# A change to a kernel

A Trainium2 kernel in raw Bass. Each change is traced through the code before it is run; then its result is given, and at the end why.

## The inputs

From the reference program:

~~~python
D_MODEL = 1024
BATCH = 1
SEQ = 256
DEPTH = 2
GRID_W = 64
CTX_LEN = 256
EPS = 1e-6
N_Q_HEADS = 8
N_KV_HEADS = 2
HEAD_DIM = 64
Q_PER_KV = N_Q_HEADS // N_KV_HEADS
ATTN_WIDTH = N_Q_HEADS * HEAD_DIM
KV_WIDTH = N_KV_HEADS * HEAD_DIM
Q_BLOCK = 128
ROPE_THETA = 10000.0
POOL_WINDOWS = (2, 4, 8, 16)
POOL_GROUP = 128
POOL_WIDTH = POOL_GROUP * len(POOL_WINDOWS)
SG_GROUPS = 4
SG_GROUP_WIDTH = 128
SG_CHUNK = 128
SG_WIDTH = SG_GROUPS * SG_GROUP_WIDTH
CONV_WIDTH = 512
CONV_K = 3
EVEN_IN = ATTN_WIDTH + 2 * KV_WIDTH + POOL_WIDTH
ODD_IN = 2 * SG_WIDTH + 3 * CONV_WIDTH
MIX_WIDTH = ATTN_WIDTH + POOL_WIDTH
N_GROUPS = 4
EXPERTS_PER_GROUP = 4
N_EXPERTS = N_GROUPS * EXPERTS_PER_GROUP
TOP_K = 2
D_EXPERT = 256
ROPE_THETA_2 = 500000.0
NEG_INF = -1e30
NORM_EPS = 1e-6
POS_OFFSET_MAX = 512
PARTIAL_ROT = HEAD_DIM // 4
N_BRANCH = 4
BRANCH_W = 4 * HEAD_DIM
D_FF = 4 * D_MODEL
MLA_HEADS = 4
MLA_NOPE = 64
MLA_ROPE = 32
MLA_V = 64
MLA_Q_LORA = 256
MLA_KV_LORA = 128
def setup_inputs(seed=0):
    out = dict(first_inputs(seed))
    for name, value in second_inputs(seed + 1).items():
        if name != "x":
            out[name + "_2"] = value
    return out
def setup_inputs(seed=0):
    import zlib
    import numpy as np
    out = dict(_drawn_inputs(seed))
    spreads = {}
    factors = {'q_gain': 6.211,
     'k_gain': 5.76,
     'sg_gain': 2.795,
     'router_g_b': 8.0,
     'router_e_b': 8.0,
     'norm1_g_2': 2.725,
     'mla_q_norm_g_2': 8.0,
     'mla_kv_norm_g_2': 8.0,
     'fox_f_bias_2': 3.177,
     'final_g_2': 2.725}
    for name, (base, spread) in spreads.items():
        noise = np.random.default_rng([zlib.crc32(name.encode()), seed]).standard_normal(out[name].shape)
        drawn = base * np.exp(spread * noise) if base else spread * noise
        out[name] = __import__('jax').numpy.asarray(drawn.astype(out[name].dtype))
    for name, factor in factors.items():
        out[name] = (out[name] * factor).astype(out[name].dtype)
    return out
~~~

## The kernel

This version passes the check below. Parts that the changes do not touch are left out, as marked.

~~~python
from contextlib import ExitStack
from itertools import chain
from concourse import mybir
from concourse.alu_op_type import AluOpType as ALU
F32 = mybir.dt.float32
I32 = mybir.dt.int32
ACT = mybir.ActivationFunctionType
AX = mybir.AxisListType.X
P = 128
EPS = 1e-6
NEG = -1e30
TWO_PI = 6.283185307179586
PIECE = 2048
NRAW = 4
NHL = 3
FIRST = 2
PE_PIECES = (4, 5, 6, 7)
VE_PIECES = (8, 9)
LATE = (10, 11)
F32R = mybir.dt.float32r
ZW = (312, 512, 512, 416, 512, 256)
CST = dict(ident=(0, 128), ones=(128, 128), tri=(256, 128), mask=(384, 256), cadd=(640, 30),
           cmul=(670, 30), ropc=(700, 128), rops=(828, 128), inv=(956, 28))
NCST = 984
COL = dict(n1a=(0, 16), n2a=(16, 16), n1b=(32, 16), n2b=(48, 16), modb=(64, 96), c=(160, 8),
           cc=(168, 8), ps=(176, 4), cw=(180, 12), sgw=(192, 512), plw=(704, 512),
           rw=(1216, 320), gq=(1536, 4), gkv=(1540, 2), pe=(1542, 128))
NCOL = 1670
ROW = dict(qkg=(0, 640), sgg=(640, 512), sgb=(1152, 512), rb=(1664, 40), fb=(1704, 8),
           fg=(1712, 1024), gb=(2736, 4096))
NROW = 6832
RKEEP = 1712
class Engine:
    def __init__(self, key, chained):
        self.key, self.chained, self.n, self.queue = key, chained, 0, []
    def do(self, fns, *after):
        fns = fns if isinstance(fns, list) else [fns]
        if self.chained and self.n:
            after = (*after, (self.key, self.n))
        self.n += 1
        self.queue.append((after, fns, self.key, 1))
        return (self.key, self.n)
    def dma(self, fn, key, count, *after):
        self.queue.append((after, [fn], key, 16))
        return (key, count)
def tokens(after):
    for t in after:
        if t is None:
            continue
        if callable(t):
            yield from tokens([t()])
        elif isinstance(t, (list, dict)):
            yield from tokens(list(t.values()) if isinstance(t, dict) else t)
        else:
            yield t
def replay(engine, unit, sems):
    seen = {}
    for after, fns, key, inc in engine.queue:
        need = {}
        for k, v in tokens(after):
            need[k] = max(need.get(k, 0), v)
        for k, v in need.items():
            if seen.get(k, 0) < v:
                unit.wait_ge(sems[k], v)
                seen[k] = v
# ... lines 66 to 70 left out
def build(nc, t_in, out, dbg=None):
    with ExitStack() as ctx:
        base = nc.sbuf_base + (-nc.sbuf_base) % 64
        arena = ctx.enter_context(nc.sbuf_tensor("arena", [P, 52500], F32))
        del arena
        where = [base]
        def at(name, off, *shape, dt=F32, parts=P):
            return nc.alloc_sbuf_tensor_at(name, [parts, *shape], dt, offset=off)
        def sb(name, *shape, dt=F32, parts=P):
            n = 1
            for d in shape:
                n *= d
            off = where[0]
            where[0] += 4 * n + (-4 * n) % 32
            return at(name, off, *shape, dt=dt, parts=parts)
        S = {}
# ... lines 87 to 97 left out
        S["x"] = sb("x", 2, 1024)
        S["xn"] = sb("xn", 2, 1024)
        S["s1"] = sb("s1", 1024)
        S["s2"] = sb("s2", 1024)
        S["grow"] = sb("grow", 2, 1024)
        S["acc"] = sb("acc", 2, 512)
        S["hT"] = sb("hT", 8, 256)
        S["raw"] = [sb(f"raw{i}", PIECE) for i in range(NRAW)]
# ... lines 106 to 128 left out
        S["ps"] = ctx.enter_context(nc.psum_tensor("ps", [P, 8, 512], F32))
        plan = emit(S, t_in, out, None, None)[0]
        _, engines, ndma = emit(S, t_in, out, plan, dbg)
        sems = {k: ctx.enter_context(nc.semaphore(f"s_{k}")) for k in
                ["pe", "ac", "ve", "po", "out", *[f"w{i}" for i in range(NRAW)],
                 *[f"d{i + 1}" for i in range(ndma)], *(["dbg"] if dbg else [])]}
        block = ctx.enter_context(nc.Block())
        @block.sync
        def _(e):
            replay(engines["sp"], e, sems)
            e.wait_ge(sems["out"], 32)
            if dbg:
                e.wait_ge(sems["dbg"], 16 * dbg.n)
        @block.tensor
        def _(e):
            replay(engines["pe"], e, sems)
        @block.scalar
        def _(e):
            replay(engines["ac"], e, sems)
        @block.vector
        def _(e):
            replay(engines["ve"], e, sems)
        @block.gpsimd
        def _(e):
            replay(engines["po"], e, sems)
def emit(S, t_in, out, plan, dbg):
    pe, ac, ve, po, sp = (Engine("pe", False), Engine("ac", True), Engine("ve", True),
                          Engine("po", True), Engine("sp", False))
    cst, col, row, mcol, sil, st, cadj, rt, lf, posi, tab16, x, xn, s1, s2, grow, acc, hT, z, big, ar, ps = (
        S[k] for k in ("cst", "col", "row", "mcol", "sil", "st", "cadj", "rt", "lf", "posi", "tab16", "x", "xn",
                       "s1", "s2", "grow", "acc", "hT", "z", "big", "ar", "ps"))
    H3, Y3 = (S["hTh"], S["hTl"]), (S["yTh"], S["yTl"])
    def C(name):
        a, n = CST[name]
        return cst[:, a:a + n]
    def K(name, a=0, n=None):
        b, m = COL[name]
        return col[:, b + a:b + (m if n is None else a + n)]
    def R(name, a=0, n=None):
        b, m = ROW[name]
        return row[:, b + a:b + (m if n is None else a + n)]
    bank_free = [[] for _ in range(8)]
    turn = dict(A=0, B=0)
    def take(pool):
        b = (0 if pool == "A" else 4) + turn[pool]
        turn[pool] = (turn[pool] + 1) % 4
        return b
    def take2():
        b = 0 if turn["A"] in (0, 3) else 2
        turn["A"] = (b + 2) % 4
        return b
    def mm(o, l, r, first, last):
        return lambda e: e.matmul(o, l, r, start=first, stop=last)
    def mm3(o, l, r, first, last):
        return [mm(o, l[0], r[0], first, False), mm(o, l[0], r[1], False, False), mm(o, l[1], r[0], False, last)]
    def tr(o, i, n=P):
        return lambda e: e.transpose(o, i, C("ident")[0:n, 0:n])
    def bc(ap, n, at=1):
        a = ap.unsqueeze(at)
        return a.broadcast_to([*a.shape[:at], n, *a.shape[at + 1:]])
    def TT(o, a, b, op):
        return lambda e: e.tensor_tensor(o, a, b, op)
    def TS(o, a, x1, x2, op0, op1=None):
        if op1 is None:
            return lambda e: e.tensor_scalar(o, a, x1, None, op0)
        return lambda e: e.tensor_scalar(o, a, x1, x2, op0, op1)
    def STT(o, a, s, b, op0, op1):
        return lambda e: e.scalar_tensor_tensor(out=o, in0=a, scalar=s, in1=b, op0=op0, op1=op1)
    def CP(o, a):
        return lambda e: e.tensor_copy(o, a)
    def AC(o, a, f=ACT.Copy, **kw):
        return lambda e: e.activation(o, a, f, **kw)
    def RED(o, i, op):
        return lambda e: e.tensor_reduce(o, i, AX, op)
    def ADDMAX(o, a, b, m):
        return lambda e: e.tensor_tensor_reduce(o, a, b, 1.0, -3e38, ALU.add, ALU.max, m)
    def RCP(o):
        return lambda e: e.reciprocal(o, o)
    def dump(name, ap, tok):
        if dbg is not None:
            dbg(name, ap, tok, sp)
    two = lambda a: a.rearrange("p (g n) -> p g n", g=2)
# ... lines 211 to 219 left out
    def chunk(n):
        if n not in chunks:
            c = chunks[n] = Chunk()
            c.free = c.pe = None
            c.ready = None
        return chunks[n]
    raw_no = {}
    def send_loads(upto):
        while state["dma"] < min(upto, len(noted) if plan is None else len(plan)):
# ... lines 229 to 241 left out
            c.landed = (f"w{r % NRAW}", 16 * (r // NRAW + 1))
            before = chunk(order[r - NRAW]) if r >= NRAW else None
            sp.dma(lambda e, c=c, src=src: e.dma_start(c.raw, src), *c.landed,
                   (lambda before=before: before.free) if before is not None else None)
    order = []
    def send_splits(n, most=NHL):
# ... lines 248 to 250 left out
        while state["split"] < len(items):
# ... lines 252 to 260 left out
            if m > n and r >= NRAW and chunk(order[r - NRAW]).free is None:
                break
            if not split and how is not None:
                if how[2] == 0 and acc_user(how[1] % 2) is None or accs == acc_limit[0] and m > n:
                    assert m > n
# ... lines 266 to 268 left out
            c = chunk(m)
            if not split:
                if how is not None:
                    c.free = [adaln_acc(c, *how)]
                continue
# ... lines 274 to 277 left out
            c.hi, c.lo = S["hi"][k][:, 0:w], S["lo"][k][:, 0:w]
            before = slot_user.get(k)
            slot_user[k] = c
            wait = (lambda before=before: before.pe) if before is not None else None
            th = ac.do(AC(c.hi, c.raw), c.landed, wait, hl_free[k])
            eng = po if how == "po" else ve
            tl = eng.do(TT(c.lo, c.raw, c.hi.bitcast(F32), ALU.subtract), th)
            c.ready = [th, tl]
            c.free = [th, tl]
    def load(src, parts=P, split=True, lo="ve"):
        noted.append((src, parts, split, lo if split else None))
        return loaded(split)
    def load_acc(src, how):
        noted.append((src, P, False, how))
        return loaded(False)
    def loaded(split):
        n = at_chunk[0]
        at_chunk[0] += 1
        send_loads(n + 1)
        send_splits(n)
        send_loads(n + 1 + NRAW)
        c = chunk(n)
        if not split:
            c.ready = [c.landed]
        return c
    def barrier():
        noted.append(None)
        assert state["split"] == at_chunk[0]
        at_chunk[0] += 1
        state["split"] = at_chunk[0]
        next_slot[0] = NHL - 1
        send_loads(at_chunk[0])
    def ahead(most):
        send_loads(at_chunk[0] + NRAW)
        send_splits(at_chunk[0], most)
    def used(c, t):
        c.pe = t
        if c.free is None or c.free_is_pe:
            c.free, c.free_is_pe = [t], True
    Chunk.free_is_pe = False
    ndma = 0
    def small(dst, src, *after):
        nonlocal ndma
        ndma += 1
        return sp.dma(lambda e: e.dma_start(dst, src), f"d{ndma}", 16, *after)
    zf = z[:, :, :].rearrange("p t n -> p (t n)")
    cx = zf[:, 0:2048].rearrange("p (t n) -> p t n", t=2)
    t_c = small(sil[:, :], t_in["colp"][:, 160:176])
    send_loads(2)
    t_cst = small(cst[:, :], t_in["cst"])
    send_loads(4)
    t_col = small(col[:, :], t_in["colp"])
    t_x = small(x[:, :, :], t_in["x"])
    t_cx = small(cx, t_in["ctx"])
    t = ac.do(AC(st[:, 0:16], sil[:, :], ACT.Exp, scale=-1.0), t_c)
    ve.do(TS(st[:, 0:16], st[:, 0:16], 1.0, None, ALU.add), t)
    ve.do(RCP(st[:, 0:16]))
    t_sil = ve.do(TT(sil[:, :], sil[:, :], st[:, 0:16], ALU.mult))
    acc_free = [None, None]
    acc_used, acc_last, acc_limit = {}, [None, None], [1]
    t_mcol, t_grow, t_gb = {}, {}, {}
    def acc_user(a):
        return acc_free[a] if acc_last[a] is None else acc_used.get(acc_last[a])
    def adaln_acc(c, l, piece, i, eng):
        a = piece % 2
        wv = kn(c.raw, 4)
        if i == 0:
            before, acc_last[a] = acc_user(a), (l, piece)
        if eng == "po":
            s = sil[:, 4 * i:4 * i + 4].unsqueeze(2).broadcast_to([P, 4, 512])
            po.do(TT(wv, wv, s, ALU.mult), c.landed, t_sil)
            po.do(TT(c.raw[:, 0:1024], c.raw[:, 0:1024], c.raw[:, 1024:2048], ALU.add))
            if i == 0:
                return po.do(TT(acc[:, a, :], wv[:, 0, :], wv[:, 1, :], ALU.add), before)
            po.do(TT(wv[:, 0, :], wv[:, 0, :], wv[:, 1, :], ALU.add))
            return po.do(TT(acc[:, a, :], acc[:, a, :], wv[:, 0, :], ALU.add))
        for k in range(4):
            s = sil[:, 4 * i + k:4 * i + k + 1]
            if i == k == 0:
                t = ve.do(TS(acc[:, a, :], wv[:, k, :], s, None, ALU.mult), c.landed, t_sil, before)
            else:
                t = ve.do(STT(acc[:, a, :], wv[:, k, :], s, acc[:, a, :], ALU.mult, ALU.add), c.landed)
        return t
    def part_of(piece):
        part, half = piece // 2, piece % 2
        return part, half, {0: 0, 1: 1, 3: 2, 4: 3}.get(part)
    def adaln_gate(l, piece, b, tp):
        part, half, _ = part_of(piece)
        g = 0 if part == 2 else 1
        dst = grow[:, g, 512 * half:512 * half + 512]
        tv = ve.do(TT(dst, dst, ps[:, b, :], ALU.add), tp, t_gb[(l, g)])
        bank_free[b] = [tv]
        t_grow[(l, g, half)] = tv
    def adaln_sum(l, piece, eng="ve"):
        part, half, j = part_of(piece)
        for i in range(2):
            c = load_acc(t_in["wmod"][l, piece, :, 2048 * i:2048 * i + 2048], (l, piece, i, eng))
        a, t = piece % 2, c.free
        def rest():
            b = take("B")
            if j is None:
                tp = pe.do([mm(ps[:, b, :], C("ones"), acc[:, a, :], True, True)], t, t_cst, bank_free[b])
                acc_used[(l, piece)] = tp
                adaln_gate(l, piece, b, tp)
            else:
                tp = pe.do([mm(ps[:, b, q:q + 1], acc[:, a, 128 * q:128 * q + 128], C("ones")[:, 0:1], True, True)
                            for q in range(4)], t, t_cst, bank_free[b])
                acc_used[(l, piece)] = tp
                m0 = 32 * l + 8 * j + 4 * half
                tv = ve.do(TT(mcol[:, m0:m0 + 4], ps[:, b, 0:4], K("modb", 48 * l + 8 * part + 4 * half, 4), ALU.add),
                           tp, t_col)
                bank_free[b] = [tv]
                t_mcol[(l, j)] = tv
        return rest
    def adaln_pe(l, piece, cdst=None):
        part, half, j = part_of(piece)
        sv = sil[:, :].rearrange("p (w k) -> p w k", w=2)
        b = take("B")
        for i in range(2):
            w = load(t_in["wmod"][l, piece, :, 2048 * i:2048 * i + 2048], split=False)
            wv = kn(w.raw, 4)
            fns = []
            for k in range(4):
                o = 4 * i + k
                if j is None:
                    fns.append(mm(ps[:, b, :], sil[:, o:o + 1].broadcast_to([P, P]), wv[:, k, :], o == 0, o == 7))
                else:
                    fns.append(mm(ps[0:2, b, :], sv[:, :, o], wv[:, k, :], o == 0, o == 7))
            tp = pe.do(fns, w.landed, t_sil, bank_free[b] if i == 0 else None)
            used(w, tp)
        a = piece % 2
        if j is not None:
            r2 = acc[0:2, a, :]
            ta = ac.do(AC(r2, ps[0:2, b, :]), tp, acc_free[a])
            bank_free[b] = [ta]
        def rest():
            if j is None:
                adaln_gate(l, piece, b, tp)
                return None
            b2 = take("B")
            acc_free[a] = pe.do([tr(ps[:, b2, 2 * q:2 * q + 2], r2[:, 128 * q:128 * q + 128], 2) for q in range(4)], ta,
                                t_cst, bank_free[b2])
            m0 = 32 * l + 8 * j + 4 * half
            bias = K("modb", 48 * l + 8 * part + 4 * half, 4)
            pv2 = ps[:, b2, 0:8].rearrange("p (q w) -> p q w", w=2)
            fns = [TT(mcol[:, m0:m0 + 4], pv2[:, :, 0], bias, ALU.add)]
            if cdst is not None:
                fns.append(TT(cdst, pv2[:, :, 1], bias, ALU.add))
            t_mcol[(l, j)] = t = ve.do(fns, acc_free[a], t_col)
            bank_free[b2] = [t]
            return t
        return rest
    def gate_bias(l, g, *free):
        n0 = 2736 + (2 * l + g) * 1024
        t_gb[(l, g)] = small(grow[:, g, :], t_in["rowp"][0:1, n0:n0 + 1024].broadcast_to([P, 1024]), *free)
    def rstd(dst, ss, inv_n, tmp, *after):
        ve.do(TS(ss, ss, inv_n, EPS, ALU.mult, ALU.add), *after)
        ve.do(TS(tmp.bitcast(I32), ss.bitcast(I32), 1, None, ALU.arith_shift_right))
        ve.do(TS(dst.bitcast(I32), tmp.bitcast(I32), -1.0, 1597463007.0, ALU.mult, ALU.add))
        for _ in range(3):
            ve.do(STT(tmp, dst, -0.5, dst, ALU.mult, ALU.mult))
            ve.do(TT(tmp, tmp, ss, ALU.mult))
            t = ve.do(STT(dst, tmp, 1.5, dst, ALU.add, ALU.mult))
        return t
    hT_free, xn_free, s1_free, s2_free = [], [], [], []
    def norm_stats(src, after, buf=s1, c0=0, *free):
        q = buf[:, 0:512]
        for h in range(2):
            for t in range(2):
                ta = ac.do(AC(q, src[:, t, 512 * h:512 * h + 512], ACT.Square,
                              accum_out=st[:, c0 + 2 * h + t:c0 + 2 * h + t + 1]),
                           after[2 * h + t] if isinstance(after, list) else after, *free)
        ss = st[:, c0:c0 + 2]
        ve.do(TT(ss, ss, st[:, c0 + 2:c0 + 4], ALU.add), ta)
        return st[:, c0 + 4:c0 + 6], rstd(st[:, c0 + 4:c0 + 6], ss, 1.0 / 1024, st[:, c0 + 6:c0 + 8])
    def norm_diag(src, after, buf=s1, c0=0, *free):
        r, t_r = norm_stats(src, after, buf, c0, *free)
        dg = buf[:, 512:768].rearrange("p (t n) -> p t n", t=2)
        return dg, ve.do([TS(dg[:, t, :], C("ident"), r[:, t:t + 1], None, ALU.mult) for t in range(2)], t_r, t_cst,
                         *free)
    def norm_T(src, diag, scale, shift, t_sc, f32, parts, *free):
        dg, t_d = diag
        res = {}
        for k in range(0, 8, 2):
            b = take("B")
# ... lines 463 to 477 left out
            ta = ac.do(AC(hi, f), tv, *free)
            tl = (po if k % 4 else ve).do(TT(lo, f, hi.bitcast(F32), ALU.subtract), ta, *free)
            res[k // 2] = [ta, tv, tl]
        s1_free[:] = [tp]
        return res
    def split_cols(f, parts, *after):
        th = ac.do(AC(parts[0], f), *after)
        tl = ve.do(TT(parts[1], f, parts[0].bitcast(F32), ALU.subtract), th, *after)
        return [th, tl]
    def pair(t, k):
        return t[k // 2] if isinstance(t, dict) else t
    def cond_scale(l, which, norm, dst):
        sc = mcol[:, 32 * l + 16 * which + 8:32 * l + 16 * which + 16]
        return ve.do(STT(dst, sc, 1.0, norm, ALU.add, ALU.mult), t_mcol[(l, 2 * which + 1)], t_col)
    def rows_of(src, wd, jobs, lo="ve", pool="B"):
        banks = [take(pool) for _ in jobs]
        for i in range(2):
# ... lines 495 to 503 left out
            used(w, toks[-1])
        return list(zip(banks, toks))
    def cols_of(src, hs, t_h, lo="ve"):
        w = load(src, lo=lo)
        wh, wl = kn(w.hi, 8), kn(w.lo, 8)
        b = take("B")
        for i in range(2):
            for k in range(8):
                tp = pe.do(mm3(ps[:, b, 256 * i:256 * i + 256], [q[:, k, 128 * i:128 * i + 128] for q in (wh, wl)],
                               [q[:, k, :] for q in hs], k == 0, k == 7), w.ready, pair(t_h, k), bank_free[b])
        used(w, tp)
        return b, tp
# ... lines 516 to 530 left out
    def weave(tasks, width, filler):
        live, tasks = [], list(tasks)
        while live or tasks:
            while tasks and len(live) < width:
                live.append(tasks.pop(0))
            for g in list(live):
                if next(g, "end") == "end":
                    live.remove(g)
                else:
                    filler()
    dgx = norm_diag(x, t_x, s1, 0, t_sil)
    dgc = norm_diag(cx, t_cx, s2, 32)
    ctx_pieces, before = [], None
    for piece in range(4):
        part, half = piece // 2, piece % 2
        rest = adaln_pe(0, piece, cadj[:, part, 4 * half:4 * half + 4])
        if before is not None:
            ctx_pieces.append(before())
        before = rest
    ctx_pieces.append(before())
    t_row = small(row[:, :], t_in["rowp"][0:1, 0:RKEEP].broadcast_to([P, RKEEP]))
    t_pos = small(posi[:, :], t_in["pos"])
    gate_bias(0, 0)
# ... lines 554 to 558 left out
                 zf[:, 2048:4096].rearrange("p (k n) -> p k n", k=8), Y3)
    tz = []
    r = rows_of(t_in["we_kv"], 256, [(H3, th, 0), (H3, th, 1), (Y3, thc, 0), (Y3, thc, 1)])
    for i, (b, tp) in enumerate(r):
        c0 = 512 if i < 2 else 1280
        tt = ve.do(CP(z[:, i % 2, c0:c0 + 256], ps[:, b, 0:256]), tp, thc, ("pe", pe.n))
        bank_free[b] = [tt]
    for t, (b, tp) in enumerate(rows_of(t_in["we_q"], 512, [(H3, th, 0), (H3, th, 1)])):
        tt = ve.do(CP(z[:, t, 0:512], ps[:, b, :]), tp)
        bank_free[b] = [tt]
    t_qk = tt
    for t, (b, tp) in enumerate(rows_of(t_in["we_p"], 512, [(H3, th, 0), (H3, th, 1)])):
        tt = ac.do(AC(z[:, t, 768:1280], ps[:, b, :]), tp)
        bank_free[b] = [tt]
        tz.append(tt)
    hT_free[:] = [tp]
    yT_free = [tp]
    barrier()
    t_hl = tp
    first = [adaln_pe(0, piece) for piece in PE_PIECES[:FIRST]]
    s1_free[:] = []
    for t in range(2):
        ve.do(TT(s1[:, 0:640], z[:, t, 0:640], z[:, t, 0:640], ALU.mult), s1_free[:], t_qk)
        ve.do(RED(st[:, 8 + 12 * t:18 + 12 * t], s1[:, 0:640].rearrange("p (h d) -> p h d", d=64), ALU.add))
        ve.do(TT(s1[:, 640:768], z[:, t, 1280:1408], z[:, t, 1280:1408], ALU.mult))
        t_r = ve.do(RED(st[:, 18 + 12 * t:20 + 12 * t], s1[:, 640:768].rearrange("p (h d) -> p h d", d=64), ALU.add))
    t_r = rstd(st[:, 32:56], st[:, 8:32], 1.0 / 64, st[:, 56:80], t_r)
    qT = big[:, 0:1024].rearrange("p (i n) -> p i n", i=4)
    kT = big[:, 1024:1536]
    for t in range(2):
        zq = z[:, t, 0:640].rearrange("p (h d) -> p h d", d=64)
        zc = z[:, t, 1280:1408].rearrange("p (h d) -> p h d", d=64)
        r = st[:, 32 + 12 * t:42 + 12 * t].unsqueeze(2).broadcast_to([P, 10, 64])
        rc = st[:, 42 + 12 * t:44 + 12 * t].unsqueeze(2).broadcast_to([P, 2, 64])
        ve.do(TT(zq, zq, r, ALU.mult), t_row)
        ve.do(TT(z[:, t, 0:640], z[:, t, 0:640], R("qkg"), ALU.mult))
        po.do(TT(zc, zc, rc, ALU.mult), t_r, t_row)
        t_kc = po.do(TT(z[:, t, 1280:1408], z[:, t, 1280:1408], R("qkg", 512, 128), ALU.mult))
        cosv, sinv = C("ropc")[:, 64 * t:64 * t + 64], C("rops")[:, 64 * t:64 * t + 64]
        z5 = z[:, t, 0:640].rearrange("p (h a b j) -> p h a b j", a=2, b=2, j=16)
        s5 = s2[:, 0:640].rearrange("p (h a b j) -> p h a b j", a=2, b=2, j=16)
        v4 = sinv.rearrange("p (a b j) -> p a b j", a=2, b=2)
        ve.do([TT(s1[:, 0:640].rearrange("p (h d) -> p h d", d=64), zq, bc(cosv, 10), ALU.mult)]
              + [TT(s5[:, :, a, q, :], z5[:, :, a, 1 - q, :], bc(v4[:, a, q, :], 10), ALU.mult)
                 for a in range(2) for q in range(2)])
        t_q = ve.do(TT(z[:, t, 0:640], s1[:, 0:640], s2[:, 0:640], ALU.add))
    s1_free[:], s2_free[:] = [], []
    for rest in first:
        rest()
    tq = []
    for i in (5, 4, 0, 1, 2, 3):
        b = take("B")
        c0 = 128 * i if i < 5 else 1280
        tp = pe.do([tr(ps[:, b, 128 * t:128 * t + 128], z[:, t, c0:c0 + 128]) for t in range(2)],
                   t_kc if i == 5 else t_q, bank_free[b])
        dst = qT[:, i, :] if i < 4 else (kT[:, 256:512] if i == 4 else kT[:, 0:256])
        t_ = ac.do(AC(dst, ps[:, b, 0:256]), tp, t_hl)
        bank_free[b] = [t_]
        tq.append(t_)
    pT = big[:, 1536:5632].rearrange("p (u k n) -> p u k n", u=4, k=4)
    pbuf = big[:, 5632:7680].rearrange("p (u n) -> p u n", u=4)
    pT_free, pb_free = [None] * 4, [None] * 4
    o_bank = {}
    yf = ar[:, 4096:6144].rearrange("p (k n) -> p k n", k=8)
    ty = {}
    def y_parts(k, t):
        ty[k // 2] = split_cols(yf[:, k:k + 2, :], [q[:, k:k + 2, :] for q in Y3], t, t_hl)
    vno = [0]
    def head(i, s):
        lo = 64 * s
        u = (2 * i + s) % 4
        for t in range(2):
            v = vno[0] % 4
            vno[0] += 1
            b = take("A")
            tp = pe.do([mm(ps[:, b, :], qT[lo:lo + 64, i, 128 * t:128 * t + 128], kT[lo:lo + 64, :], True, True)],
                       tq, bank_free[b])
            m, sm = st[:, 80 + v:81 + v], st[:, 84 + v:85 + v]
            ve.do(RED(m, ps[:, b, :], ALU.max), tp, pb_free[v])
            tv = ve.do(TS(m, m, -0.125, None, ALU.mult))
            ta = ac.do(AC(pbuf[:, v, :], ps[:, b, :], ACT.Exp, bias=m, scale=0.125, accum_out=sm), tv, pb_free[v])
            bank_free[b] = [ta]
            yield
            ve.do(RCP(sm), ta)
            tv = ve.do(TS(pbuf[:, v, :], pbuf[:, v, :], sm, None, ALU.mult))
            b = take("B")
            tp = pe.do([tr(ps[:, b, 128 * k:128 * k + 128], pbuf[:, v, 128 * k:128 * k + 128]) for k in range(4)],
                       tv, bank_free[b])
            pb_free[v] = tp
            t_p = ac.do(AC(pT[:, u, :, 128 * t:128 * t + 128], ps[:, b, :].rearrange("p (k n) -> p k n", k=4)), tp,
                        pT_free[u])
            bank_free[b] = [t_p]
            yield
        b = take("B")
        fns = []
        for k in range(4):
            vv = z[:, k % 2, 1408 + lo:1472 + lo] if k < 2 else z[:, k % 2, 640 + lo:704 + lo]
            fns.append(mm(ps[lo:lo + 64, b, 0:256], vv, pT[:, u, k, :], k == 0, k == 3))
        tp = pe.do(fns, t_p, bank_free[b])
        pT_free[u] = tp
        t_ = ve.do(CP(yf[lo:lo + 64, i, :], ps[lo:lo + 64, b, 0:256]), tp, t_hl)
        bank_free[b] = [t_]
        if i % 2 and s:
            y_parts(i - 1, t_)
    def pooling():
        w = load(t_in["pm"], split=False)
        pm = w.raw.rearrange("p (k g n) -> p k g n", k=2, g=4)
        ta = []
        for g in range(0, 4, 2):
            b = take("B")
            tp = pe.do([mm(ps[:, b, 256 * i:256 * i + 256], z[:, k, 768 + 128 * (g + i):896 + 128 * (g + i)],
                           pm[:, k, g + i, :], k == 0, k == 1) for i in range(2) for k in range(2)],
                       w.landed, tz, bank_free[b])
            used(w, tp)
            ta.append(ac.do(AC(s1[:, 256 * g:256 * g + 512], ps[:, b, :]), tp, t_q))
            bank_free[b] = [ta[-1]]
        yield
        for g in range(4):
            b = take("B")
            tp = pe.do([mm(ps[:, b, 0:256], K("plw", 128 * g, 128), s1[:, 256 * g:256 * g + 256], True, True)],
                       ta[g // 2], t_col, bank_free[b])
            tv = ve.do(TS(yf[:, 4 + g, :], ps[:, b, 0:256], K("ps", g, 1), None, ALU.mult), tp, t_hl)
            bank_free[b] = [tv]
            if g % 2:
                y_parts(3 + g, tv)
            yield
        s1_free[:] = [tp]
    def conditions():
        before = None
        for piece in VE_PIECES:
            rest = adaln_sum(0, piece, "po")
            for _ in range(5):
                yield
            if before is not None:
                before()
            before = rest
        yield
        before()
    for piece in PE_PIECES[FIRST:]:
        adaln_pe(0, piece)()
    def later():
        if next(cond, "end") == "end" and not ended:
            ended.append(1)
            barrier()
            ahead(1)
    cond, ended = conditions(), []
    weave([pooling(), *[head(i, s) for i in range(4) for s in range(2)]], 4, later)
    assert ended
    hl_free[0] = hl_free[1] = [("pe", pe.n)]
    hl_free[2] = [t_hl]
    tx, tp = out_proj(t_in["we_out"], Y3, ty, (0, 0))
    dump("x0", x, tx)
    gfree = tx[-1:]
    cT_free = []
    def router(l, t_h):
        L = rt[:, 0:40].rearrange("p (t n) -> p t n", t=2)
        b = take("B")
        rw = K("rw", 160 * l, 160).rearrange("p (k n) -> p k n", k=8)
        fns = []
        for t in range(2):
            fns += [mm(ps[:, b, 20 * t:20 * t + 20], hT[:, k, 128 * t:128 * t + 128], rw[:, k, :],
                       k == 0, k == 7) for k in range(8)]
        tp = pe.do(fns, t_h, t_col, bank_free[b])
        tv = ve.do(TT(L, ps[:, b, 0:40].rearrange("p (t n) -> p t n", t=2), bc(R("rb", 20 * l, 20), 2),
                      ALU.add), tp, t_row)
        bank_free[b] = [tv]
        G, E_ = L[:, :, 0:4], L[:, :, 4:20]
        gm, gs = rt[:, 40:42], rt[:, 42:44]
        m1, m2, d = rt[:, 44:46], rt[:, 46:48], rt[:, 48:50]
        w1, w2 = rt[:, 50:52], rt[:, 52:54]
        v3 = lambda a, n: rt[:, a:a + n].rearrange("p (t n) -> p t n", t=2)
        ge, gk, gc, em, k1, k2, cu, comb, pen = (v3(56, 8), v3(64, 8), v3(72, 8), v3(80, 32), v3(112, 32),
                                                 v3(144, 32), v3(176, 32), v3(208, 32), v3(240, 8))
        b3 = lambda a, n: a.unsqueeze(2).broadcast_to([P, 2, n])
        def first_only(k, c):
            ve.do([lambda e, t=t: e.tensor_tensor_scan(c[:, t, :], k[:, t, :], k[:, t, :], 0.0,
                                                       ALU.add, ALU.bypass) for t in range(2)])
            ve.do(STT(k, c, 1.0, k, ALU.is_equal, ALU.mult))
# ... lines 737 to 752 left out
        ta = ac.do(AC(d, d, ACT.Exp), tv)
# ... lines 754 to 759 left out
        def to_rows():
            b = take("B")
            tp = pe.do([tr(ps[0:16, b, 128 * t:128 * t + 128], comb[:, t, :]) for t in range(2)], tv, bank_free[b])
            t_ = ve.do(CP(tab16[:, :], ps[0:16, b, 0:256]), tp, cT_free[:])
            bank_free[b] = [t_]
            return t_
        return to_rows
    hidh, hidl, ex = S["hidh"], S["hidl"], S["ex"][:, :].rearrange("p (u n) -> p u n", u=4)
    def experts(l, t_h, extra):
        ex_free, hid_free, tps = [None, None], [None, None], [None, None]
        done = {}
        rests = []
        for e_ in range(18):
            if e_ < 16:
# ... lines 774 to 809 left out
            if e_ >= 2:
                q = e_ - 2
                w = load(t_in["wdn"][l, q // 2, :, 2048 * (q % 2):2048 * (q % 2) + 2048], lo="po")
                wh, wl = kn(w.hi, 2), kn(w.lo, 2)
                fns = []
# ... lines 815 to 826 left out
            if e_ in extra:
                if rests:
                    rests.pop(0)()
                rest = extra[e_]()
                if rest is not None:
                    rests.append(rest)
        for rest in rests:
            rest()
        hT_free[:] = [tp]
        cT_free[:] = [tp]
# ... lines 837 to 851 left out
    acc_limit[0] = 4
    extra = {e_: (lambda e_=e_: adaln_sum(1, e_ - 2)) for e_ in range(2, 12)}
    for piece in LATE:
        extra[piece + 2] = lambda piece=piece: adaln_sum(0, piece)
    kept = []
    for piece in (10, 11):
        extra[piece + 4] = lambda piece=piece: kept.append(adaln_sum(1, piece))
    tx = experts(0, th, extra)
    gate_bias(1, 1, tx[-1:])
    dump("x1", x, tx)
    t_sc = cond_scale(1, 0, K("n1a", 8, 8), cadj[:, 3, :])
    th = norm_T(x, norm_diag(x, tx, s1, 0, s1_free[:]), cadj[:, 3, :], mcol[:, 32:40], t_sc, hT, H3, hT_free[:])
    v_ = xn[:, :, :].rearrange("p t n -> p (t n)")[:, 0:1024].rearrange("p (t n) -> p t n", t=2)
    for t, (b, tp) in enumerate(rows_of(t_in["wo_v"], 512, [(H3, th, 0), (H3, th, 1)])):
        tv = ve.do(CP(v_[:, t, :], ps[:, b, :]), tp, xn_free[:])
        bank_free[b] = [tv]
        ve.do(TT(s1[:, 512 * t:512 * t + 512], v_[:, t, :], v_[:, t, :], ALU.mult), s1_free[:])
# ... lines 869 to 871 left out
    for t in range(2):
        zg = v_[:, t, :].rearrange("p (g c) -> p g c", g=4)
        ve.do(TT(zg, zg, st[:, 16 + 4 * t:20 + 4 * t].unsqueeze(2).broadcast_to([P, 4, 128]), ALU.mult))
        t_v = ve.do(TT(v_[:, t, :], v_[:, t, :], R("sgg"), ALU.mult), t_row)
    uT = zf[:, 0:1024].rearrange("p (g n) -> p g n", g=4)
    hxT = zf[:, 1024:2048].rearrange("p (g n) -> p g n", g=4)
# ... lines 878 to 882 left out
    for name, dst in (("wo_u", uT), ("wo_hx", hxT), ("wo_bg", bgT)):
# ... lines 884 to 887 left out
        if name == "wo_u":
            for rest in kept:
                rest()
            t_u = ta
        if name == "wo_hx":
            for g in range(4):
                b = take("B")
                tp = pe.do([mm(ps[:, b, 128 * t:128 * t + 128], v_[:, t, 128 * g:128 * g + 128],
                               K("sgw", 128 * g, 128), True, True) for t in range(2)], t_v, t_col, bank_free[b])
                s_ = s2[:, 256 * g:256 * g + 256]
                tv = ve.do(TT(s_.rearrange("p (t n) -> p t n", t=2), ps[:, b, 0:256].rearrange("p (t n) -> p t n", t=2),
# ... lines 899 to 901 left out
                if g % 2:
                    yt[g // 2] = split_cols(uT[:, g - 1:g + 1, :], [q[:, g - 1:g + 1, :] for q in Y3], tv)
            xn_free[:] = [tp]
    for j in range(2):
        b, tp = cols_of(t_in["wo_cg"][j], H3, th)
        tv = ve.do(TT(zT[:, 2 * j:2 * j + 2, 1:257], two(ps[:, b, :]), hxT[:, 2 * j:2 * j + 2, :], ALU.mult), tp, ta)
        bank_free[b] = [tv]
# ... lines 909 to 917 left out
    tx, tp = out_proj(t_in["wo_out"], Y3, yt, (1, 0))
# ... lines 919 to 921 left out
    T = [K("plw", 56 * i, 56) for i in range(6)]
# ... lines 923 to 931 left out
    PI = 3.1415925
# ... lines 933 to 944 left out
    def area(n):
        a = off[0]
        off[0] += n
        return ar[:, a:a + n]
# ... lines 949 to 959 left out
    cmpb = area(400)
    cmb = acc[:, :, :].rearrange("p a n -> p (a n)")
    oTs = S["oTs"][:, :].rearrange("p (n i m) -> p n i m", n=4, i=2)
    mzb = xn[:, :, :].rearrange("p t n -> p (t n)")
    mixf = mzb.rearrange("p (k n) -> p k n", k=8)
    dmask = K("sgw").rearrange("p (t n) -> p t n", t=2)
# ... lines 966 to 981 left out
    def layer2(l, tx):
        th = norm_T(x, norm_diag(x, tx, s1, 0, s1_free[:]), K("n1b", 8 * l, 8), None, t_col, hT, H3, hT_free[:])
        zo = [0]
        for wd in ZW:
            zo.append(zo[-1] + wd)
        tz = []
        for i, wd in enumerate(ZW):
            r = rows_of(t_in["wz"][l, :, 8 * zo[i]:8 * zo[i] + 8 * wd], wd, [(H3, th, 0), (H3, th, 1)],
                        lo="po" if i % 2 else "ve")
            for t, (b, tp) in enumerate(r):
                o, i_ = z[:, t, zo[i]:zo[i] + wd], ps[:, b, 0:wd]
# ... lines 993 to 1015 left out
        def lift():
            for i in range(4):
                while not lifts:
                    yield
                n = lifts.pop(0)
                w = load(t_in["wbr"][l, n], split=False)
                wv = w.raw.rearrange("p (k d) -> p k d", k=2)
                if i == 3:
                    assert n in (2, 3) and len(to) == 4
                    hl_free[2] = [("pe", pe.n)]
                    hl_free[0] = [("po", po.n), ("ve", ve.n)]
                    barrier()
                    ahead(2)
                for d in range(0, 8, 2):
# ... lines 1030 to 1039 left out
                    elif i < 3:
                        tsum[d] = (g2, po.do(TT(g2, g2, tsum[d][0], ALU.add), t, tsum[d][1]))
                    else:
                        mx = mixf[:, d:d + 2, :]
                        t = ve.do(TT(mx, g2, tsum[d][0], ALU.add), tsum[d][1], to[0], xn_free[:])
                        ts[d // 2] = split_cols(mx, [q[:, d:d + 2, :] for q in H3], t, ("pe", pe.n))
                    yield
        ts = {}
        def fillers():
            yield from gate_tiles()
            yield from lift()
        gen = fillers()
        def fill():
            next(gen, None)
        Z = lambda t, a, n: z[:, t, a:a + n]
        zr = z[:, :, 312:1080].rearrange("p t (h d) -> p t h d", d=64)
        zi = z[:, :, 0:288].rearrange("p t (h d) -> p t h d", d=32)
        SM = 288
        RQ, VV, ML, FQ, FV = 312, 1080, 1336, 1752, 2264
        tok = {}
        HB = lambda ap, h: ap[64 * (h % 2):64 * (h % 2) + 64]
        causal = lambda t, n: C("mask")[:, 256 - n:256]
        to = {}
        def indexer():
            t_i = rope(zi[:, :, :, 0:8], 4, 24, tz[0])
            b = take("B")
            tp = pe.do([tr(ps[:, b, 256 * i + 128 * t:256 * i + 128 * t + 128], Z(t, 128 * i, 128))
                        for i in range(2) for t in range(2)], t_i, bank_free[b])
            ta1 = ac.do(AC(mq[:, 0:2, :], ps[:, b, :].rearrange("p (i n) -> p i n", i=2)), tp, t_hl)
# ... lines 1069 to 1071 left out
            td = ve.do([CP(kd[:, t, :].rearrange("p (r d) -> p r d", r=4), bc(Z(t, 256, 32), 4)) for t in range(2)],
                       s2_free[:])
            tp = pe.do([tr(ps[:, b, 128 * t:128 * t + 128], kd[:, t, :]) for t in range(2)], td, bank_free[b])
            kiT = mq[:, 2, :]
            ta2 = ac.do(AC(kiT, ps[:, b, 0:256]), tp)
# ... lines 1077 to 1081 left out
            for t in (1, 0):
# ... lines 1083 to 1117 left out
                ve.do(TS(wk, wk, -2e38, NEG, ALU.is_gt, ALU.mult))
                tok["sel"] = ve.do(TT(dmask[:, t, 0:nk], wk, mk_, ALU.min), tok.get("dmfree"))
                yield
            s1_free[:] = []
            s2_free[:] = [tok["sel"]]
        def heads():
            tok["r"] = t_h = rope(zr[:, :, :, 0:16], 8, 16, tz[1], tz[2])
            for dst, c0 in ((nq[:, 0], 0), (nq[:, 1], 128), (dq[:, 0], 448), (dq[:, 1], 576)):
                b = take("B")
                tp = pe.do([tr(ps[:, b, 128 * t:128 * t + 128], Z(t, RQ + c0, 128)) for t in range(2)], t_h,
                           bank_free[b])
                ta = ac.do(AC(dst, ps[:, b, 0:256]), tp, t_hl)
                bank_free[b] = [ta]
            for i, c0 in enumerate((320, 384, 704)):
                b = take("B")
                k2 = mzb[:, 256 * i:256 * i + 256].rearrange("p (t n) -> p t n", t=2)
                td = po.do([CP(k2[:, t, :].rearrange("p (r d) -> p r d", r=2), bc(Z(t, RQ + c0, 64), 2))
                            for t in range(2)], t_h, xn_free[:])
                tp = pe.do([tr(ps[:, b, 128 * t:128 * t + 128], k2[:, t, :]) for t in range(2)], td, bank_free[b])
                tok["kk"] = ac.do(AC(kk[:, i], ps[:, b, 0:256]), tp, t_hl)
                bank_free[b] = [tok["kk"]]
            xn_free[:] = [tp]
            yield
        def compress():
            t_h = tok["r"]
            w2 = [load(t_in["wcmp"][l, :, 2048 * s:2048 * s + 2048], parts=64, split=False) for s in range(2)]
            b = take("B")
            tp = pe.do([tr(ps[0:64, b, 256 * s + 128 * t:256 * s + 128 * t + 128], Z(t, c0, 64))
                        for s, c0 in ((0, RQ + 256), (1, VV)) for t in range(2)], t_h, tz[2], bank_free[b])
            kcT = mzb[0:64, 1024:1536]
            t_ = ac.do(AC(kcT, ps[0:64, b, :]), tp, xn_free[:])
            bank_free[b] = [t_]
            G = pbs[1][0:64, 0:1024].rearrange("p (s m c) -> p s m c", s=2, m=32)
            fns = []
            for s in range(2):
                src = kcT[:, 256 * s:256 * s + 256]
                fns.append(CP(G[:, s, :, 15], K("pe", 64 * l + 32 * s, 32)[0:64, :]))
                for hh in range(2):
                    fns.append(CP(G[:, s, 16 * hh:16 * hh + 16, 0:15],
                                  src[:, 16 * hh:16 * hh + 240].rearrange("p (w m) -> p m w", m=16)))
            tv = po.do(fns, t_, pb_user[1], t_hl, t_col)
            yield
            kvc = cmpb[0:64, 0:32].rearrange("p (s c) -> p s c", s=2)
# ... lines 1161 to 1174 left out
            b = take("B")
            tp = pe.do([tr(ps[0:15, b, 0:64], kvc[:, 0, 0:15], 64), tr(ps[0:15, b, 64:128], kvc[:, 1, 0:15], 64)],
                       tv, bank_free[b])
            t_vc = ve.do([CP(kr[:, 0:64], ps[0:15, b, 0:64]), CP(kr[:, 64:128], ps[0:15, b, 0:64]),
# ... lines 1179 to 1185 left out
            b = take("B")
            tp = pe.do([tr(ps[:, b, 0:15], kr, 15)], t_vc, bank_free[b])
            t_kc = ve.do(CP(kct[:, 0:15], ps[:, b, 0:15]), tp)
            bank_free[b] = [t_kc]
            yield
            b = take2()
            pcp = cmpb[:, 256:376].rearrange("p (t h c) -> p t h c", t=2, h=4)
            tp = pe.do([mm(ps[:, b + h % 2, 32 * t + 16 * (h // 2):32 * t + 16 * (h // 2) + 15],
                           HB(nq, h)[:, h // 2, 128 * t:128 * t + 128], HB(kct, h)[:, 0:15], True, True)
                        for t in range(2) for h in range(4)], t_kc, tok["kk"], bank_free[b], bank_free[b + 1])
            ca, cm = C("cadd"), C("cmul")
            fns = []
# ... lines 1198 to 1219 left out
            for t in range(2):
                bb = take("B")
                tp = pe.do([tr(ps[0:15, bb, 128 * h:128 * h + 128], pcp[:, t, h, :]) for h in range(4)], tv,
                           bank_free[bb])
                tok["cmp"] = ac.do(AC(pcT[:, :, 128 * t:128 * t + 128],
# ... lines 1225 to 1227 left out
        def attend(name, q, k, scale, mask, gate, toks, slot, then=None):
            pT = pTs[slot]
            for t in range(2):
# ... lines 1231 to 1244 left out
                tv = ve.do(RCP(sm), ta)
                if gate is not None:
                    tv = ve.do(TT(sm, sm, gate[:, t, :], ALU.mult), tok["sg"])
                pap = pb[:, 0:4 * n].rearrange("p (h n) -> p h n", h=4)
                tv = po.do(TT(pap, pap, sm.unsqueeze(2).broadcast_to([P, 4, n]), ALU.mult), tv)
                yield
                for kt in range(t + 1):
                    bb = take("B")
                    tp = pe.do([tr(ps[:, bb, 128 * h:128 * h + 128], pap[:, h, 128 * kt:128 * kt + 128])
                                for h in range(4)], tv, bank_free[bb])
                    dst = pT[0][:, :, 128 * t:128 * t + 128] if kt == 0 else pT[1]
# ... lines 1256 to 1279 left out
        def pv(a, h, slot):
            return [(Z(0, a(h), 64), pTs[slot][0][:, h, :], 0), (Z(1, a(h), 64), pTs[slot][1][:, h, :], 128)]
# ... lines 1282 to 1334 left out
        def mla():
            mz = mzb.rearrange("p (t n) -> p t n", t=2)
            done = lambda: values(0, lambda h: [(mz[:, 0, 768 + 64 * h:832 + 64 * h], pTs[0][0][:, h, :], 0),
                                                (mz[:, 1, 768 + 64 * h:832 + 64 * h], pTs[0][1][:, h, :], 128)],
                                  tok["mla"], [0])
            yield from attend("mla", lambda h, t: mq[0:96, h, 128 * t:128 * t + 128], lambda h, n: mk[0:96, h, 0:n],
                              96 ** -0.5, causal, None, lambda: tok["mk"], 0, done)
# ... lines 1342 to 1388 left out
        def dsa():
            done = lambda: values(3, lambda h: pv(lambda h: VV + 192, h, 0), tok["dsa"], [0])
            yield from attend("dsa", dsa_q, kkh(2), 0.125, lambda t, n: dmask[:, t, 0:n], None,
                              lambda: [tok["kk"], tok["sel"]], 0, done)
        def nsa_sel():
            yield from attend("nsel", nsa_q, kkh(0), 0.125, causal, sgl[:, :, 4:8], lambda: tok["kk"], 0)
        def nsa_win():
            done = lambda: values(1, lambda h: [(tok["vct"], tok["pcT"][:, h, :], 0)]
                                  + pv(lambda h: VV + 64, h, 0) + pv(lambda h: VV + 128, h, 1),
                                  [tok["cmp"], tok["nsel"], tok["nwin"]], [0, 1])
            yield from attend("nwin", nsa_q, kkh(1), 0.125, causal, sgl[:, :, 8:12], lambda: tok["kk"], 1, done)
        pb_user, pT_user = [None, None], [None, None]
        for _ in heads():
# ... lines 1402 to 1405 left out
        for _ in gen:
# ... lines 1407 to 1412 left out
        tx, tp = out_proj(t_in["wout"][l], H3, ts, None, lo="po")
# ... lines 1414 to 1464 left out
    tx, _ = layer2(0, tx)
    tx, pt = layer2(1, tx)
    t_fg = small(grow[:, 0, :], t_in["rowp"][0:1, 1712:2736].broadcast_to([P, 1024]), *pt)
    r, t_r = norm_stats(x, tx, s1, 0, s1_free[:])
# ... lines 1469 to 1475 left out
    def put(name, v):
        a, n = CST[name]
        c[:, a:a + n] = v
# ... lines 1479 to 1501 left out
def layout(np, i):
    def rows(w, n):
        k, m = w.shape[-2] // P, w.shape[-1] // n
        lead = w.shape[:-2]
        w = w.reshape(*lead, k, P, m, n)
        r = len(lead)
        return np.ascontiguousarray(np.transpose(w, (*range(r), r + 2, r + 1, r, r + 3)).reshape(*lead, m, P, k * n))
    def cols(v):
        return v.reshape(-1, P).T
# ... lines 1511 to 1515 left out
    def put(name, v):
        b, n = COL[name]
        colp[:v.shape[0], b:b + n] = v
# ... lines 1519 to 1539 left out
    d["rowp"] = np.concatenate([np.tile(qg, 8), np.tile(kg, 2), a["sg_gain"].reshape(-1), a["sg_b"].reshape(-1),
# ... lines 1541 to 1587 left out
def kernel(**inputs):
# ... lines 1589 to 1593 left out
    t_in = {k: nc.dram_tensor(f"in_{k}", v.shape, mybir.dt.from_np(v.dtype), kind="ExternalInput").ap()
            for k, v in arrays.items()}
    out = nc.dram_tensor("out_x", (P, 2, 1024), F32, kind="ExternalOutput").ap()
# ... lines 1597 to 1601 left out
~~~

## The check

Each version is built for the chip and then run in the instruction-level simulator with its race detector on. The run must end, and the outputs must be finite and agree with the reference within bounds. A version can fail by a data race, a semaphore race, a deadlock, NaN or inf, wrong values, a read of memory that it has not written, or a refusal by the build. The simulator fills memory that was never written with NaN and refuses most reads of bytes that still belong to an earlier tile. The race detector takes semaphore waits and drains, with what follows from them, as order. Queue order serves between TensorE's matmuls and transposes, except in the row-tile case below; on another engine it does not order a compute instruction's write after an earlier compute instruction's read, whatever the distance. It also counts as data races, when nothing orders them, two engines on one PSUM bank and 32-partition quadrant, reads included; two matmuls from different row tiles of one tiling mode into one bank and quadrant; and two Pool instructions in which different Q7 cores both read or both write the same 16 partitions, the cores being counted from each operand's start partition. A wait on an engine's compute instruction covers its earlier compute instructions. Most reads of SBUF or PSUM bytes last written under another tensor's name are refused, padding included.

## Change 1, to the kernel above

~~~diff
--- before.py
+++ after.py
@@ -14,6 +14,7 @@
 NRAW = 4
 NHL = 3
 FIRST = 2
+WAIT = 26
 PE_PIECES = (4, 5, 6, 7)
 VE_PIECES = (8, 9)
 LATE = (10, 11)
@@ -333,11 +334,11 @@
     ve.do(TS(st[:, 0:16], st[:, 0:16], 1.0, None, ALU.add), t)
     ve.do(RCP(st[:, 0:16]))
     t_sil = ve.do(TT(sil[:, :], sil[:, :], st[:, 0:16], ALU.mult))
-    acc_free = [None, None]
+    r2_free = [None, None]
     acc_used, acc_last, acc_limit = {}, [None, None], [1]
     t_mcol, t_grow, t_gb = {}, {}, {}
     def acc_user(a):
-        return acc_free[a] if acc_last[a] is None else acc_used.get(acc_last[a])
+        return [] if acc_last[a] is None else acc_used.get(acc_last[a])
     def adaln_acc(c, l, piece, i, eng):
         a = piece % 2
         wv = kn(c.raw, 4)
@@ -407,15 +408,15 @@
             used(w, tp)
         a = piece % 2
         if j is not None:
-            r2 = acc[0:2, a, :]
-            ta = ac.do(AC(r2, ps[0:2, b, :]), tp, acc_free[a])
+            r2 = xn[0:2, a, 0:512]
+            ta = ac.do(AC(r2, ps[0:2, b, :]), tp, r2_free[a])
             bank_free[b] = [ta]
         def rest():
             if j is None:
                 adaln_gate(l, piece, b, tp)
                 return None
             b2 = take("B")
-            acc_free[a] = pe.do([tr(ps[:, b2, 2 * q:2 * q + 2], r2[:, 128 * q:128 * q + 128], 2) for q in range(4)], ta,
+            r2_free[a] = tr_ = pe.do([tr(ps[:, b2, 2 * q:2 * q + 2], r2[:, 128 * q:128 * q + 128], 2) for q in range(4)], ta,
                                 t_cst, bank_free[b2])
             m0 = 32 * l + 8 * j + 4 * half
             bias = K("modb", 48 * l + 8 * part + 4 * half, 4)
@@ -423,7 +424,7 @@
             fns = [TT(mcol[:, m0:m0 + 4], pv2[:, :, 0], bias, ALU.add)]
             if cdst is not None:
                 fns.append(TT(cdst, pv2[:, :, 1], bias, ALU.add))
-            t_mcol[(l, j)] = t = ve.do(fns, acc_free[a], t_col)
+            t_mcol[(l, j)] = t = ve.do(fns, tr_, t_col)
             bank_free[b2] = [t]
             return t
         return rest
@@ -592,8 +593,8 @@
         rc = st[:, 42 + 12 * t:44 + 12 * t].unsqueeze(2).broadcast_to([P, 2, 64])
         ve.do(TT(zq, zq, r, ALU.mult), t_row)
         ve.do(TT(z[:, t, 0:640], z[:, t, 0:640], R("qkg"), ALU.mult))
-        po.do(TT(zc, zc, rc, ALU.mult), t_r, t_row)
-        t_kc = po.do(TT(z[:, t, 1280:1408], z[:, t, 1280:1408], R("qkg", 512, 128), ALU.mult))
+        ve.do(TT(zc, zc, rc, ALU.mult))
+        ve.do(TT(z[:, t, 1280:1408], z[:, t, 1280:1408], R("qkg", 512, 128), ALU.mult))
         cosv, sinv = C("ropc")[:, 64 * t:64 * t + 64], C("rops")[:, 64 * t:64 * t + 64]
         z5 = z[:, t, 0:640].rearrange("p (h a b j) -> p h a b j", a=2, b=2, j=16)
         s5 = s2[:, 0:640].rearrange("p (h a b j) -> p h a b j", a=2, b=2, j=16)
@@ -610,7 +611,7 @@
         b = take("B")
         c0 = 128 * i if i < 5 else 1280
         tp = pe.do([tr(ps[:, b, 128 * t:128 * t + 128], z[:, t, c0:c0 + 128]) for t in range(2)],
-                   t_kc if i == 5 else t_q, bank_free[b])
+                   t_q, bank_free[b])
         dst = qT[:, i, :] if i < 4 else (kT[:, 256:512] if i == 4 else kT[:, 0:256])
         t_ = ac.do(AC(dst, ps[:, b, 0:256]), tp, t_hl)
         bank_free[b] = [t_]
@@ -684,18 +685,16 @@
             yield
         s1_free[:] = [tp]
     def conditions():
-        before = None
+        rests = []
+        xn_free[:] = list(r2_free)
         for piece in VE_PIECES:
-            rest = adaln_sum(0, piece, "po")
-            for _ in range(5):
-                yield
-            if before is not None:
-                before()
-            before = rest
-        yield
-        before()
-    for piece in PE_PIECES[FIRST:]:
-        adaln_pe(0, piece)()
+            rests.append(adaln_sum(0, piece, "po"))
+            yield
+        for _ in range(WAIT):
+            yield
+        for rest in rests:
+            rest()
+            yield
     def later():
         if next(cond, "end") == "end" and not ended:
             ended.append(1)
~~~

### Trace

1. The hunks, in the diff's order.
   - Hunk 1 adds `WAIT = 26`. `PE_PIECES = (4, 5, 6, 7)`, `FIRST = 2`, `VE_PIECES = (8, 9)` and `LATE = (10, 11)` stay.
   - Hunk 2 renames `acc_free` to `r2_free`. `acc_user(a)` returns `[]` while `acc_last[a]` is None.
   - Hunk 3 moves `r2` from `acc[0:2, a, :]` to `xn[0:2, a, 0:512]`, with its wait on `r2_free[a]`.
   - Hunk 4 makes the mcol add wait on `tr_`, the same transpose token.
   - Hunk 5 moves two multiplies on `z[:, t, 1280:1408]` from Pool to Vector and drops `t_kc`.
   - Hunk 6 makes the transpose for i = 5 wait on `t_q`.
   - Hunk 7 rewrites `conditions()`, sets `xn_free`, and deletes `for piece in PE_PIECES[FIRST:]: adaln_pe(0, piece)()`.

2. r2 in xn. Piece 0 has a = 0 and writes `xn[0:2, 0, 0:512]` after the matmul token `tp`. Its `rest()` transposes four 128-column slices after `ta` and stores the token in `r2_free[0]`. Piece 1 does the same with a = 1. Is piece 2's write ordered after piece 0's read? The loop calls `before()` for piece 0 while handling piece 1, so `r2_free[0]` is already set when piece 2's `adaln_pe` passes it to `ac.do`. Piece 3 finds `r2_free[1]` set while piece 2 is handled. Shape: source `ps[0:2, b, :]` has 512 columns and so does the destination. The transposes read two partitions from 0 with a 2 by 2 identity, which is legal. `norm_diag` uses s1 and s2, not xn, in this phase. This is closed by the `r2_free[a]` argument.

3. Later writers of xn. `conditions()` sets `xn_free[:] = list(r2_free)` on its first `next`, during weave, before `out_proj` is called. The list then holds the tokens of pieces 2 and 3. Whether `out_proj` uses xn and waits on `xn_free` is in lines left out. Later printed users (`v_`, `kcT`, `k2`) do pass `xn_free[:]`.

4. acc. Pieces 4 and 5 have part 2 and j None, so they never touch acc, and no PE piece now does. The first acc writes come from `adaln_acc` for piece 8 (a = 0) and piece 9 (a = 1), with `before` equal to `[]`, and no earlier access needs ordering. Does the `acc_user(...) is None` test in `send_splits` refuse piece 8? `[]` is not None, so it proceeds. Both sums may be open at once, since they use different halves. Piece 10 next wants a = 0; its load lies beyond the barrier in `later`, and both rests run before `conditions` ends, so `acc_used[(0, 8)]` is set. `acc_used.get` therefore yields a token. The `accs` count is partly left out and is not judged.

5. Filler count. `conditions()` now yields 2 + 26 + 2 = 30 times, so call 31 ends it. The weave supplies one call per yield: pooling yields 1 + 4 = 5, and each head yields 2 per t, 4 in all, times 8 heads = 32. The total is 37. Call 31 exists, so `assert ended` holds and the barrier is emitted. The load order is pm, piece 8 twice, piece 9 twice, barrier. `chunks` numbering is consistent between the plan pass and the second pass because both run the same code.

6. The rests in the weave. `rest()` takes a B bank and issues four one-column matmuls from acc after `c.free`, `t_cst` and `bank_free[b]`. The Vector add waits on `tp` and `t_col`. Piece 8: part 4, half 0, j = 3, m0 = 24. Piece 9: part 4, half 1, m0 = 28. Those give mcol columns 24 to 31. Bank reuse is closed by `bank_free[b] = [tv]`.

7. The z multiplies on Vector. `ve` is chained, so each `do` waits for the previous one by semaphore. `rc` comes from `rstd(...)`, earlier on Vector. `t_row` is waited on two instructions before. `t_q` for t = 1 follows both multiplies for both t, and a wait on an engine's compute instruction covers its earlier compute instructions. The i = 5 transpose is ordered and `t_kc` has no remaining printed reader in that loop. The later `t_kc` in `compress` is a local of its own. SBUF operands all start at partition 0, so the quadrant hazard on Vector does not arise.

8. The deleted loop. `PE_PIECES[FIRST:]` is (6, 7), while `first` covers only (4, 5). Who else computes pieces 6 and 7 for layer 0? The printed calls with l = 0 are: the ctx loop for 0 to 3, `first` for 4 and 5, VE_PIECES for 8 and 9, LATE for 10 and 11. The entries `adaln_sum(1, ...)` write columns 32 and up. None takes 6 or 7.

9. What those pieces wrote. Piece 6: part 3, half 0, j = 2, m0 = 0 + 16 + 0 = 16, so `mcol[:, 16:20]`. Piece 7: m0 = 20, so `mcol[:, 20:24]`. Both set `t_mcol[(0, 2)]`. Tally of layer 0 after the change: pieces 0, 1 write 0:8; 2, 3 write 8:16; 8, 9 write 24:32. Columns 16:24 have no writer in the printed code.

10. Is 16:24 read? `cond_scale(l, which, ...)` takes the scale at `32 * l + 16 * which + 8`, which for l = 0, which = 1 is 24:32. The companion shift sits eight columns lower, at 16:24, as `mcol[:, 32:40]` does beside scale 40:48 in the printed layer 1 `norm_T` call. The call for the norm before `experts(0, th, extra)` is in lines left out (837 to 851), but `th` for `experts` must come from a norm with this shift, or the two deleted weight pieces would have served nothing. Could that call fail earlier by naming `t_mcol[(0, 2)]`? The printed layer 1 call names only `t_sc` and `cond_scale` names only odd j, so a missing key is possible but not indicated.

11. Effect. The shift is read per partition over columns that no instruction has written, on every schedule. The bytes are never-written memory; if the read went through, NaN would spread through hT, router and experts to the output.

12. Weighing. The moved r2, the acc handover, the filler count and the Vector multiplies close on printed lines, apart from whether `out_proj` uses xn and from the `accs` count, which the lines left out leave open. The missing pieces 6 and 7 do not close. The fault is certain on any schedule, and its first sign is expected to be the read of unwritten `mcol[:, 16:24]` at the second norm of layer 0. NaN downstream is the close alternative, and a build-time missing key a lesser one. The forecast is a failure by a read of never-written memory.

Verdict before the run: it reads memory that it has not written, or goes out of bounds (chance of passing: 3 in 100).

### Result

The version read memory that it had not written, or went out of bounds.

~~~text
RuntimeError: Attempt to read data for sbuf tensor mcol_52 (id: 10) accessed memory that's uninitialized
~~~

## Trying a fix

Steps 8 to 10 already found this fault. The message's `mcol_52` is the `mcol` tensor whose columns 16:24 lost their writers, pieces 6 and 7, when hunk 7 deleted the loop over `PE_PIECES[FIRST:]`. With `FIRST = 2`, `first` covers only 4 and 5; `FIRST = 4` supplies the other two.

~~~diff
--- before.py
+++ after.py
@@ -14,5 +14,5 @@
 NRAW = 4
 NHL = 3
-FIRST = 2
+FIRST = 4
 WAIT = 26
 PE_PIECES = (4, 5, 6, 7)
~~~

`first` now computes pieces 4 to 7, in the old load order. They take the four B banks; the gate rests of 4 and 5 release two before the rests of 6 and 7 need one each. Both `r2` halves differ and wait on pieces 2 and 3, and `xn_free` later picks up the new tokens. The filler count is untouched. The remaining risk is in the left-out lookahead, which the first failure may have hidden. A pass is likely. Chance of passing: 85 in 100.

The patched version passed the check.

The run confirms that computing pieces 6 and 7 removes the refused read; it was not run on a chip. The patch cures the fault and keeps the rewritten `conditions()` and the deleted loop. It gives up the placement of those pieces after the q and k transposes, and leaves the constant's split between early and later pieces without effect. Putting the loop back after `conditions()` would supply the same writers. The WAIT count and the moved `r2` were not tested alone.

## Why change 1 failed

The deciding rule, that memory must be written before it is read, comes from the check's text. Before the change the deleted loop protected these columns, because it ran every piece that `first` left over. The call that reads them is left out, but the passing patch adds writers of `mcol` for columns 16:24 alone, so the refused bytes lay there. A chip would be harmed: the code never computes the shift, so whatever SBUF held would be used as one (not run on a chip).

The trace in hindsight. The forecast was right, by the real cause. Steps 8 and 9 decided it: the count of pieces and of `mcol` columns. One step is false, without effect on the forecast: step 4 says that piece 10 next wants a = 0 of acc. In the printed `extra`, `adaln_sum(1, 0)` comes first, at `e_ = 2`, and piece 10 of layer 0 only at `e_ = 12`; the handover still reads `acc_used[(0, 8)]`, which is set by then. Step 10 rested on left-out lines for the reading call, inferring it from the layer 1 call and from the purpose of the deleted pieces; the message supports it by naming the tensor, and the passing patch narrows it to the columns. The result also settles the doubt about a missing `t_mcol[(0, 2)]` key: the build went through and the simulator reached a read. Step 3's open point, whether `out_proj` waits on `xn_free`, is not settled by the failing run; the patched version keeps the moved `r2` and passes the check.

To carry over. When a rewrite of a scheduling routine also removes a neighbouring loop over work pieces, list every piece index that is still issued and the destination columns each one writes, and look for a column range left with no writer.
